# A change to a kernel

A Trainium2 kernel in raw Bass. Each change is traced through the code before it is run; then its result is given, and at the end why.

## The inputs

From the reference program:

~~~python
D_MODEL = 1024
BATCH = 1
SEQ = 512
DEPTH = 1
N_MIXERS = 2
N_ATTN_LAYERS = (DEPTH + N_MIXERS - 1) // N_MIXERS
N_FOURIER_LAYERS = DEPTH // N_MIXERS
N_DIFF_HEADS = 8
DIFF_HEAD_DIM = D_MODEL // N_DIFF_HEADS // 2
DIFF_V_DIM = 2 * DIFF_HEAD_DIM
Q_BLOCK = 128
N_FOURIER_GROUPS = 4
FOURIER_GROUP_DIM = D_MODEL // N_FOURIER_GROUPS
N_EXPERT_GROUPS = 4
EXPERTS_PER_GROUP = 4
N_EXPERTS = N_EXPERT_GROUPS * EXPERTS_PER_GROUP
EXPERT_TOP_K = 2
D_EXPERT = D_MODEL // 2
N_ADA = 6
ADA_INIT_SCALE = 0.5
EPS = 1e-6
DEPTH_2 = 2
N_ATTN_HEADS = 8
HEAD_DIM = D_MODEL // 16
ATTN_DIM = N_ATTN_HEADS * HEAD_DIM
FORGET_BIAS_MEAN = 3.0
POOL_WINDOWS = (2, 4, 8, 16)
N_POOL_GROUPS = len(POOL_WINDOWS)
POOL_GROUP_DIM = D_MODEL // 8
POOL_DIM = N_POOL_GROUPS * POOL_GROUP_DIM
EVEN_IN_DIM = 3 * ATTN_DIM + N_ATTN_HEADS + POOL_DIM
EVEN_MIX_DIM = ATTN_DIM + POOL_DIM
CONV_DIM = D_MODEL
CONV_WIDTH = 31
D_FF = 2816
FFN_CONV_WIDTH = 3
N_EVEN = (DEPTH_2 + 1) // 2
def setup_inputs(seed=0):
    out = dict(first_inputs(seed))
    for name, value in second_inputs(seed + 1).items():
        if name != "x":
            out[name + "_2"] = value
    return out
def setup_inputs(seed=0):
    import zlib
    import numpy as np
    out = dict(_drawn_inputs(seed))
    spreads = {}
    factors = {'norm_mix': 5.969,
     'norm_ffn': 4.306,
     'attn_lam_q1': 200.0,
     'attn_lam_k1': 53.16,
     'attn_lam_q2': 8.0,
     'attn_lam_k2': 8.0,
     'attn_subln': 6.316,
     'router_group_b': 8.0,
     'router_expert_b': 8.0,
     'even_q_norm_g_2': 6.118,
     'even_k_norm_g_2': 4.964,
     'odd_dw_b_2': 3.254,
     'odd_ln_b_2': 6.627,
     'ffn_conv_b_2': 3.172}
    for name, (base, spread) in spreads.items():
        noise = np.random.default_rng([zlib.crc32(name.encode()), seed]).standard_normal(out[name].shape)
        drawn = base * np.exp(spread * noise) if base else spread * noise
        out[name] = __import__('jax').numpy.asarray(drawn.astype(out[name].dtype))
    for name, factor in factors.items():
        out[name] = (out[name] * factor).astype(out[name].dtype)
    return out
~~~

## The kernel

This version passes the check below. Parts that the changes do not touch are left out, as marked.

~~~python
from contextlib import ExitStack
import concourse.bass as bass
from concourse import mybir
F32 = mybir.dt.float32
F32R = mybir.dt.float32r
I32 = mybir.dt.int32
U32 = mybir.dt.uint32
ALU = mybir.AluOpType
ACT = mybir.ActivationFunctionType
AX = mybir.AxisListType
P = 128
T = 512
NT = T // P
D = 1024
KC = D // P
H = 8
DH = 64
NE = 16
NG = 4
# ... lines 20 to 22 left out
FC = FF // P
WIN = (2, 4, 8, 16)
TAPS = 31
SLOTS = 4
AHEAD = 2
# ... lines 28 to 36 left out
POOL_TAPS = 9
# ... lines 38 to 40 left out
class Cols:
    def __init__(self, widths):
        self.at, self.n = {}, 0
        for name, w in widths:
            self.at[name] = (self.n, w)
            self.n += w
    def __getitem__(self, name):
# ... lines 48 to 54 stand in the diff
              ("q_norm", 1), ("k_norm", 1), ("pool_scale", NG), ("odd_norm", KC), ("dw_b", KC),
              ("ln_g", KC), ("ln_b", KC), ("dw_w", KC * TAPS), ("ffn_norm", 2 * KC),
              ("ffn_w", 2 * FC * 2 * 3), ("ffn_b", 2 * FC * 2)])
class Stream:
    def __init__(self, sem, name, src, raw, hi, lo):
# ... lines 60 to 63 left out
        self.used = sem(f"{name}_used")
# ... lines 65 to 70 left out
    def split_hi(self, act, i, c):
        s = c % SLOTS
        act.wait_ge(self.loaded[s], i * 16 + 16 * (c // SLOTS + 1))
        act.wait_ge(self.used, i * SLOTS + (c + 1))
        act.activation(self.hi[:, s, :], self.raw[:, s, :], ACT.Copy).then_inc(self.hi_done, 1)
    def split_lo(self, dve, i, c):
        s = c % SLOTS
        dve.wait_ge(self.hi_done, i * SLOTS + (c + 1))
        dve.tensor_tensor(self.lo[:, s, :], self.raw[:, s, :], self.hi[:, s, :].bitcast(F32),
                          ALU.subtract).then_inc(self.lo_done, 1)
    def ready(self, pe, i, c):
        pe.wait_ge(self.lo_done, i * SLOTS + (SLOTS + c + 1))
    def multiplied(self, eng, i, c):
        eng.wait_ge(self.used, i * SLOTS + (SLOTS + c + 1))
    def parts(self, c, k, n=P):
        s = c % SLOTS
        return self.hi[:, s, k * n:(k + 1) * n], self.lo[:, s, k * n:(k + 1) * n]
class ExpertStream:
    def __init__(self, sem, src, ring, hi, lo, loaded):
# ... lines 90 to 93 left out
        self.used = sem("m_used")
    def load(self, sp, base, i, c):
        sp.wait_ge(self.lo_done, base + (c + 1))
        sp.dma_start(self.ring[:, c], self.src[bass.ds(i, 1), c]).then_inc(self.loaded[c][0], 16)
    def split_hi(self, act, base, lap, c):
        loaded, before = self.loaded[c % RING]
        act.wait_ge(loaded, lap * 16 + (before + 16 * (c // RING + 1)))
        act.wait_ge(self.used, base + (c + 1))
        act.activation(self.hi[c % PARTS_M], self.ring[:, c % RING], ACT.Copy).then_inc(self.hi_done, 1)
    def split_lo(self, dve, base, c):
        dve.wait_ge(self.hi_done, base + (c + 1))
        dve.tensor_tensor(self.lo[c % PARTS_M], self.ring[:, c % RING], self.hi[c % PARTS_M].bitcast(F32),
                          ALU.subtract).then_inc(self.lo_done, 1)
    def ready(self, pe, base, c):
        pe.wait_ge(self.lo_done, base + (RING + c + 1))
    def multiplied(self, eng, base, c):
        eng.wait_ge(self.used, base + (PARTS_M + c + 1))
    def parts(self, c, k, n):
        return self.hi[c % PARTS_M][:, k * n:(k + 1) * n], self.lo[c % PARTS_M][:, k * n:(k + 1) * n]
def build(nc, a, out):
    ctx = ExitStack()
    with ctx:
        def sb(name, shape, dt=F32, stack=ctx):
            return stack.enter_context(nc.sbuf_tensor(name, shape, dt))
        def sem(name):
            return ctx.enter_context(nc.semaphore(name))
        const = sb("const", [P, CONST.n])
        param = sb("param", [P, PARAM.n])
        x = sb("x", [P, KC, T])
        with ExitStack() as st:
            h_hi = sb("h_hi", [P, KC, T], F32R, stack=st)
            h_lo = sb("h_lo", [P, KC, T], F32R, stack=st)
# ... lines 126 to 131 stand in the diff
        mod = sb("mod", [P, 6 * KC])
        scale1 = sb("scale1", [P, KC])
        scale2 = sb("scale2", [P, KC])
        cond = sb("cond", [P, KC])
        gain_e = sb("gain_e", [P, KC])
        scrap = sb("scrap", [P, 1])
        at_p = tmp
# ... lines 139 to 153 left out
        lam_prod = sb("lam_prod", [P, 2])
        lam_exp = sb("lam_exp", [P, 2])
        neg_lam = sb("neg_lam", [P, 2])
        subln = sb("subln", [P, 1])
        o_ssq = sb("o_ssq", [P, NT, H])
        o_std = sb("o_std", [P, NT, H])
# ... lines 160 to 177 stand in the diff
                qk_sq = sb("qk_sq", [P, KC, T], stack=st2)
            c_rows = sb("c_rows", [P, H, T], stack=st)
            v2 = sb("v2", [P, NT, T], stack=st)
            u2 = sb("u2", [P, NG, 16 + T], stack=st)
# ... lines 182 to 209 left out
        with ExitStack() as st:
# ... lines 211 to 235 left out
            m_lo = sb("m_lo", [P, PARTS_M - SLOTS, 1024], F32R, stack=st)
            e_x = [e_x0, sb("e_x1", [P, D], stack=st)]
            e_y = [e_y0, sb("e_y1", [P, D], stack=st)]
        h_dram = nc.dram_tensor("h_dram", (T, D), F32, kind="Internal").ap()
# ... lines 240 to 245 stand in the diff
        def PR(name, i=0, w=None):
            s = PARAM[name]
            return param[:, s] if w is None else param[:, s.start + i:s.start + i + w]
        def PR_at(name, i, per=1, off=0):
            s = PARAM[name]
            at = i * per + (s.start + off)
            return param[:, at:at + 1] if isinstance(i, int) else param[:, bass.ds(at, 1)]
        sa = Stream(sem, "a", a["w_a"], raw, w_hi, w_lo)
# ... lines 254 to 257 left out
        in_ada = [sem(f"in_ada{q}") for q in range(4)]
        fetched = [sem(f"fetched{s}") for s in range(2)]
# ... lines 260 to 264 left out
        ada_step, mod_cols, mod_done = sems("ada_step mod_cols mod_done")
        adb_step = sem("adb_step")
# ... lines 267 to 269 left out
        acc_free, v_out = sems("acc_free v_out")
        lam_step, lam_mm, lam_e = sems("lam_step lam_mm lam_e")
        hd_ready, s_ready, s_free, nm_ready, exp_ready = sems("hd_ready s_ready s_free nm_ready exp_ready")
        r_ready, c_ready, a1_ready, a_ready = sems("r_ready c_ready a1_ready a_ready")
        tr_ready, pt_ready, o_ready, o_copied, o_squared = sems("tr_ready pt_ready o_ready o_copied o_squared")
# ... lines 275 to 300 left out
        def _(sp):
            sp.dma_start(const[:], a["const"]).then_inc(in_const, 16)
# ... lines 303 to 305 left out
            for q in range(4):
                sp.dma_start(ada[:, q], a["ada_a"][q]).then_inc(in_ada[q], 16)
# ... lines 308 to 334 left out
        def _(act):
            norm = [0]
            def rms_square(n, j, k, ready=None, src=x, sem=x_new):
                if ready is not None:
                    act.wait_ge(sem, ready + j + 1)
# ... lines 340 to 343 left out
            def two_squares(ready):
                for j, k in enumerate(LAST_FIRST):
                    if j == KC - 2:
                        sqrt_table()
                    act.wait_ge(x_new, ready + j + 1)
                    for half in range(2):
                        act.wait_ge(sq_free, KC * 2 + 2 * j + half + 1)
                        act.activation(tmp[:, (2 * j + half) % 4], x[:, k], ACT.Square,
                                       scale=PR("norm_final", k, 1) if half else 1.0).then_inc(sq_done, 1)
            def sqrt_table():
                act.activation(scrap[:], C("one"), ACT.Sqrt)
            def rms_squares(n, ready=None, src=x, order=range(KC), sem=x_new):
                for j, k in enumerate(order):
                    rms_square(n, j, k, ready, src, sem)
# ... lines 358 to 363 left out
            def rms_std(n):
                act.wait_ge(sq_free, 4 + KC * (n + 1))
                act.activation(std, ps[:, SSQ, 0:P], ACT.Sqrt, bias=C("eps"), scale=1.0 / D).then_inc(std_done, 1)
            def hi_parts(at, bias=None):
                for k in range(KC):
                    act.wait_ge(t_done, at + k + 1)
                    if bias is None:
                        ins = act.activation(h_hi[:, k], tmp[:, k % 4], ACT.Copy)
                    else:
                        ins = act.activation(h_hi[:, k], tmp[:, k % 4], ACT.Identity, bias=bias(k))
                    ins.then_inc(hhi_done, 1)
            act.wait_ge(in_const, 48)
            act.activation(cond[:], PR("c"), ACT.Silu).then_inc(cond_done, 1)
            act.wait_ge(in_x, 16)
            rms_squares(0)
# ... lines 379 to 401 stand in the diff
                    act.activation(at_p[:, t % 2 * 2 + half], at_p[:, t % 2 * 2 + half], ACT.Exp,
                                   bias=at_nm[:, t % 2, half:half + 1],
                                   accum_out=at_sum[:, t % 2, half:half + 1]).then_inc(exp_ready, 1)
            def evict_turned(i, t):
                act.wait_ge(tr_ready, i * 8 + (2 + t + 1))
                act.wait_ge(o_ready, i * 8 + (t + 1))
                act.activation(at_pt[:, t % 2], ps[:, 4 + t % 2].rearrange("p (k c) -> p k c", k=NT), ACT.Copy)\
                   .then_inc(pt_ready, 1)
            def squares_of_o(i, t):
                act.wait_ge(o_copied, i * 8 + (2 + t + 1))
                act.wait_ge(o_squared, i * 8 + (t + 1))
                act.activation(junk[:, t % 2], o[:, t % NT, bass.ds((i * 2 + t // NT) * P, P)], ACT.Square,
# ... lines 414 to 423 stand in the diff
            exps(0, 0)
            exps(0, 1)
            evict_turned(0, 0)
            with act.Fori(0, H // 2 - 1) as i:
# ... lines 428 to 430 left out
            act.activation(o_std[:], o_ssq[:], ACT.Sqrt, bias=C("eps"), scale=1.0 / P).then_inc(o_std_done, 1)
            for k in range(KC):
                act.wait_ge(o_tr, k + 1)
                act.activation(h_hi[:, k], ps[:, k % 4], ACT.Copy, scale=subln[:, 0:1]).then_inc(hhi_done, 1)
# ... lines 435 to 443 left out
            act.activation(r44[:, 1], r44[:, 0], ACT.Exp).then_inc(route_exp, 1)
            act.wait_ge(route_sel, 2)
            act.activation(r4[:, 9], r4[:, 8], ACT.Exp).then_inc(route_exp, 1)
            act.sem_inc(silu_done, 1)
            act.sem_inc(y_evicted, 1)
            act.wait_ge(rounds_done, 1)
            n_rounds = act.value_load(rounds[0:1, 0:1], min_val=1, max_val=NT)
            def expert_tokens_hi(n):
                act.wait_ge(e_turned, n + 3)
                act.activation(e_hi[:].rearrange("p (b k) c -> p b (k c)", b=2), ps[:, 0:2], ACT.Copy).then_inc(e_hi_done, 1)
# ... lines 454 to 457 left out
            def hidden_hi(n):
                act.wait_ge(hid_turned, n + 2)
                act.activation(hid_hi[:].rearrange("p f c -> p (f c)"), ps[:, 4], ACT.Copy).then_inc(hid_hi_done, 1)
            def evict_y(base, c, n, s):
                sm.multiplied(act, base, c)
                act.wait_ge(y_free, n + 1)
                act.activation(e_y[s][:].rearrange("p (b c) -> p b c", b=2), ps[:, 5:7], ACT.Copy).then_inc(y_evicted, 1)
# ... lines 465 to 496 left out
            act.activation(std, ps[:, SSQ, 0:P], ACT.Sqrt, bias=C("eps"), scale=1.0 / D).then_inc(std_done, 1)
            act.wait_ge(rms_step, 2)
            act.activation(std, rms_t[:, 1], ACT.Sqrt, bias=C("eps")).then_inc(std_done, 1)
            act.sem_inc(q2_done, 2)
            act.wait_ge(w2_in, 32)
            act.activation(wf_hi[:], w_f[:], ACT.Copy).then_inc(wf_hi_done, 1)
# ... lines 503 to 505 left out
            with act.Fori(0, 2) as i:
                for c in range(SLOTS):
                    sb_.split_hi(act, i, c + AHEAD)
                    sb_.multiplied(act, i, c)
                    act.activation(k2[:, bass.ds(i * SLOTS + c, 1)], ps[:, c % 2:c % 2 + 1], ACT.Copy).then_inc(q2_done, 1)
# ... lines 511 to 580 left out
            def ffn_act(f, n, t_at, i0, c0):
                rms_std(n)
                hi_parts(t_at)
                with act.Fori(0, 2 * FC // SLOTS) as it:
                    for c in range(SLOTS):
# ... lines 586 to 589 left out
                        act.activation(tmp[:, c], ps[:, c], ACT.Identity,
                                       scale=PR_at("ffn_w", it, 6, 3 * p + (f * 2 + val) * 3 * FC + 2),
                                       bias=PR_at("ffn_b", it, 2, p + (f * 2 + val) * FC)).then_inc(tap0, 1)
                        if val:
# ... lines 594 to 596 left out
                            act.activation(gv_hi[:, bass.ds(it * 2 + p, 1)], tmp[:, c:c + 1], ACT.Copy).then_inc(ghi_done, 1)
# ... lines 598 to 608 left out
            with act.Fori(0, KC // 2) as it:
                for c in range(SLOTS):
                    sb_.split_hi(act, it + 22, 2 + c + AHEAD)
                    if c % 2:
# ... lines 613 to 617 left out
                        for j in range(PE_TAPS):
                            act.activation(diag[:, p, j], C("ident"), ACT.Copy,
                                           scale=PR_at("dw_w", it, 2 * TAPS, p * TAPS + POOL_TAPS + j))\
                               .then_inc(diag_done, 1)
                        act.wait_ge(glu_done, it * 2 + (2 + p + 1))
                        act.activation(part[:, p], glu[:, p, 0:T], ACT.Copy,
                                       scale=PR_at("dw_w", it, 2 * TAPS, p * TAPS)).then_inc(prod_done, 1)
                        for j in range(1, POOL_TAPS):
                            n = p * (POOL_TAPS - 1) + j - 1
                            act.wait_ge(part_step, it * (2 * POOL_TAPS - 2) + (n + 1))
                            act.activation(prod[:, n % 4], glu[:, p, j:j + T], ACT.Copy,
                                           scale=PR_at("dw_w", it, 2 * TAPS, p * TAPS + j)).then_inc(prod_done, 1)
            rms_squares(7, ready=0, src=conv, sem=centred)
            rms_std(7)
            for k in range(KC):
                act.wait_ge(t_done, 5 * KC + k + 1)
                act.activation(act_out[:, k], tmp[:, k % 4], ACT.Silu, bias=PR("ln_b", k, 1)).then_inc(ln_silu, 1)
                act.wait_ge(ln_silu, k + 1)
                act.activation(h_hi[:, k], act_out[:, k], ACT.Copy).then_inc(hhi_done, 1)
# ... lines 637 to 639 left out
        def _(pe):
# ... lines 641 to 648 left out
            def spread(rows, bank):
                for t in range(NT):
                    last = pe.matmul(ps[:, bank, t * P:(t + 1) * P], C("pick", t * P, P), rows, start=True, stop=True,
                                     skip_group_check=True)
# ... lines 653 to 658 left out
            def parts_made(k, at):
                pe.wait_ge(hlo_done, at + k + 1)
            def product(dst, w, k, first, last, src_hi=None, src_lo=None):
                hi, lo = w
                a_hi = h_hi[:, k] if src_hi is None else src_hi
                a_lo = h_lo[:, k] if src_lo is None else src_lo
                pe.matmul(dst, hi, a_hi, start=first, stop=False, skip_group_check=True)
                pe.matmul(dst, hi, a_lo, start=False, stop=False, skip_group_check=True)
                return pe.matmul(dst, lo, a_hi, start=False, stop=last, skip_group_check=True)
            def product_t(dst, w, k, t, first, last):
                hi, lo = w
                tok = slice(t * P, (t + 1) * P)
                pe.matmul(dst, h_hi[:, k, tok], hi, start=first, stop=False, skip_group_check=True)
                pe.matmul(dst, h_lo[:, k, tok], hi, start=False, stop=False, skip_group_check=True)
                return pe.matmul(dst, h_hi[:, k, tok], lo, start=False, stop=last, skip_group_check=True)
            pe.sem_inc(sa.used, SLOTS)
            pe.sem_inc(sq_free, 4)
            pe.wait_ge(ones_done, 1)
            pe.wait_ge(in_const, 48)
            rms_sums(0)
            pe.wait_ge(ada_step, KC)
            for m in range(2 * KC):
# ... lines 681 to 717 stand in the diff
                    last = pe.matmul(ps[:, t % 2 * 2 + half], hd_qk[d, j, 0, q * P:(q + 1) * P], hd_qk[d, j, 1, :],
                                     start=True, stop=True, skip_group_check=True)
                last.then_inc(s_ready, 1)
            def turn(i, t):
                pe.wait_ge(a_ready, i * 8 + (t + 1))
                pe.wait_ge(pt_ready, i * 8 + (t + 1))
                for k in range(NT):
                    last = pe.transpose(ps[:, 4 + t % 2, k * P:(k + 1) * P], at_p[:, t % 2 * 2, k * P:(k + 1) * P],
                                        C("ident"))
# ... lines 727 to 748 stand in the diff
            scores(0, 1)
            turn(0, 0)
            with pe.Fori(0, H // 2 - 1) as i:
                attention_pe(i, True)
# ... lines 753 to 760 left out
            for i in range(6, 8):
                for c in range(SLOTS):
# ... lines 763 to 770 left out
                    last.then_inc(sa.used, 1)
# ... lines 772 to 798 left out
            def turn_tokens(pair, n, s):
                pe.wait_ge(fetched[s], pair * 16 + (ADB_FETCHED + 16))
# ... lines 801 to 804 left out
            def expert_in(base, c0, bank):
                for b in range(4):
# ... lines 807 to 813 left out
                    last.then_inc(sm.used, 1)
# ... lines 815 to 820 left out
            def expert_down(base, c0, n):
                pe.wait_ge(hid_lo_done, n + 2)
                pe.wait_ge(y_evicted, n + 1)
                for f in range(FEC):
# ... lines 825 to 831 left out
                    last.then_inc(sm.used, 1)
# ... lines 833 to 849 left out
            with pe.Fori(0, n_rounds) as r:
                with pe.Fori(0, NE // 2) as m:
                    for s in range(2):
                        pe.wait_ge(onehot_done, r * NE + m * 2 + (s + 1))
                        for t in range(NT):
                            last = pe.matmul(ps[:, SSQ, bass.ds(m * 8 + s * 4, 4)], onehot[:, s, t],
                                             tok_table[:, t, bass.ds(m * 2 + s, 1)], start=(t == 0), stop=(t == NT - 1),
                                             skip_group_check=True)
# ... lines 858 to 876 left out
            for t in range(NT):
                pe.wait_ge(y_added, t + 1)
                for k in LAST_FIRST:
                    ins = pe.transpose(ps[:, k, t * P:(t + 1) * P], y_tok[:, 0, t, k * P:(k + 1) * P], C("ident"))
# ... lines 881 to 966 left out
            def g_scores(i, t):
# ... lines 968 to 974 left out
                pe.matmul(ps[:, t % 2, q * P:(q + 1) * P], C("ident"), C("causal"), start=False, stop=True,
                          skip_group_check=True).then_inc(g_s, 1)
# ... lines 977 to 1026 left out
            for g in range(NG):
# ... lines 1028 to 1030 left out
                pe.matmul(ps[:, 2 + g % 2], w_pool[:, g], win[:, g, 16:], start=True, stop=True,
                          skip_group_check=True).then_inc(pool_mm, 1)
# ... lines 1033 to 1073 left out
            def chunk_pair(it, first):
                for c in range(SLOTS):
# ... lines 1076 to 1081 left out
                    last.then_inc(sb_.used, 1)
# ... lines 1083 to 1086 left out
            pe.sem_inc(pe_taps, 2)
# ... lines 1088 to 1099 left out
        def _(dve):
            def rms_spread(n, mean=False):
                if mean:
                    dve.wait_ge(sq_free, 4 + KC * (n + 1))
                    dve.tensor_scalar(rstd, ps[:, SSQ, 0:P], 1.0 / D, None, ALU.mult).then_inc(rstd_done, 1)
# ... lines 1105 to 1107 left out
            def normalise(h_at, gain, bias=None):
# ... lines 1109 to 1111 left out
                def lo(k):
                    dve.wait_ge(hhi_done, h_at + k + 1)
                    if bias is None:
                        ins = dve.tensor_tensor(h_lo[:, k], tmp[:, k % 4], h_hi[:, k].bitcast(F32), ALU.subtract)
                    else:
                        ins = dve.scalar_tensor_tensor(out=h_lo[:, k], in0=tmp[:, k % 4], scalar=bias(k),
                                                       in1=h_hi[:, k].bitcast(F32), op0=ALU.add, op1=ALU.subtract)
                    ins.then_inc(hlo_done, 1)
# ... lines 1120 to 1125 left out
            dve.memset(ones[:], 1.0).then_inc(ones_done, 1)
            dve.sem_inc(sa.lo_done, SLOTS)
            dve.sem_inc(s_free, 2)
            dve.sem_inc(o_copied, 2)
# ... lines 1130 to 1134 left out
            for k in range(KC):
                dve.wait_ge(in_ada[k // 2], 16)
                if k == 0:
                    ins = dve.tensor_scalar(ada_acc[:], ada[:, 0, 0], cond[:, 0:1], None, ALU.mult)
                else:
                    dve.wait_ge(ada_step, k)
                    ins = dve.scalar_tensor_tensor(out=ada_acc[:], in0=ada[:, k // 2, k % 2], scalar=cond[:, k:k + 1],
                                                   in1=ada_acc[:], op0=ALU.mult, op1=ALU.add)
                ins.then_inc(ada_step, 1)
            rms_spread(0)
            dve.wait_ge(mod_cols, 1)
            dve.tensor_tensor(mod[:, 0:2 * KC], ps[:, SSQ, 16:16 + 2 * KC], PR("ada_b", 0, 2 * KC), ALU.add)\
               .then_inc(mod_done, 1)
            dve.wait_ge(mod_done, 1)
            dve.scalar_tensor_tensor(out=scale1[:], in0=mod[:, KC:2 * KC], scalar=1.0, in1=PR("norm_mix"),
                                     op0=ALU.add, op1=ALU.mult).then_inc(mod_done, 1)
            dve.wait_ge(mod_done, 2)
            dve.wait_ge(rb_done, 1)
# ... lines 1153 to 1177 stand in the diff
            dve.tensor_scalar(neg_lam[:, 1:2], neg_lam[:, 0:1], LAM_INIT, None, ALU.subtract).then_inc(lam_step, 1)
            dve.tensor_scalar(subln[:], PR("subln"), 1.0 - LAM_INIT, None, ALU.mult).then_inc(lam_step, 1)
# ... lines 1180 to 1186 stand in the diff
                for half in range(2):
                    last = dve.tensor_tensor_reduce(
                        out=at_p[:, t % 2 * 2 + half], in0=ps[:, t % 2 * 2 + half],
                        in1=hd_bias[:, t % 8 // NT, (NT - 1 - q) * P:(NT - 1 - q) * P + T], scale=1.0, scalar=-BIG,
                        op0=ALU.add, op1=ALU.max, accum_out=at_m[:, t % 2, half:half + 1])
                last.then_inc(s_free, 1)
                dve.wait_ge(s_free, i * 8 + (2 + t + 1))
                dve.tensor_scalar(at_nm[:, t % 2], at_m[:, t % 2], -1.0, None, ALU.mult).then_inc(nm_ready, 1)
            def combined(i, t):
# ... lines 1196 to 1199 left out
                dve.tensor_scalar(at_p[:, 2 * s], at_p[:, 2 * s], at_r[:, s, 0:1], None, ALU.mult).then_inc(a1_ready, 1)
                dve.tensor_scalar(at_c[:, s], at_r[:, s, 1:2], neg_lam[:, 1:2], None, ALU.mult).then_inc(c_ready, 1)
                dve.wait_ge(a1_ready, i * 8 + (t + 1))
                dve.wait_ge(c_ready, i * 8 + (t + 1))
                dve.scalar_tensor_tensor(out=at_p[:, 2 * s], in0=at_p[:, 2 * s + 1], scalar=at_c[:, s, 0:1],
# ... lines 1205 to 1218 stand in the diff
            combined(0, 0)
# ... lines 1220 to 1225 stand in the diff
            dve.wait_ge(o_copied, 2 + NT * H)
            for t in range(NT):
                ot = o[:, t].rearrange("p (h c) -> p h c", h=H)
                dve.tensor_tensor(ot, ot, o_r[:, t].unsqueeze(2).broadcast_to([P, H, P]), ALU.mult)\
# ... lines 1230 to 1242 left out
            dve.sem_inc(sm.lo_done, RING)
# ... lines 1244 to 1256 left out
            def link(ins):
                steps[0] += 1
                ins.then_inc(route, 1)
# ... lines 1260 to 1263 left out
            pri = over(C("pri"), 1, T4)
# ... lines 1265 to 1294 left out
            TE = [P, NT, NE]
            tok = over(C("tok"), 2, TE)
# ... lines 1297 to 1311 left out
            dve.tensor_scalar(iota_r[:], C("iota"), 1.0, None, ALU.add).then_inc(iota_done, 1)
# ... lines 1313 to 1556 left out
            dve.sem_inc(conv_done, 4)
            dve.sem_inc(glo_done, 2)
# ... lines 1559 to 1564 left out
            dve.sem_inc(glu_done, 2)
            def at(ap, q):
                return ap[:, q:q + 1] if isinstance(q, int) else ap[:, bass.ds(q, 1)]
            def taps_dve(it, p):
                q = it * 2 + p
                own, fresh = ps[:, 4 + p:5 + p], ps[:, RB:RB + 1]
                for n in range(DVE_TAPS):
# ... lines 1572 to 1576 left out
                    if n == 0:
                        ins = dve.tensor_scalar(fresh, src, w, PR_at("dw_b", it, 2, p), ALU.mult, ALU.add)
                    else:
# ... lines 1580 to 1583 left out
                        ins = dve.scalar_tensor_tensor(out=dst, in0=src, scalar=w, in1=acc, op0=ALU.mult, op1=ALU.add)
                    ins.then_inc(dve_tap, 1)
# ... lines 1586 to 1610 left out
            for k in range(KC):
                dve.tensor_tensor(conv[:, k], conv[:, k], ps[:, RB], ALU.subtract).then_inc(centred, 1)
            rms_spread(7)
            dve.wait_ge(rb_done, 8)
            for k in range(KC + 2):
                if k < KC:
                    if k >= 4:
                        dve.wait_ge(ln_silu, k - 3)
                    dve.scalar_tensor_tensor(out=tmp[:, k % 4], in0=conv[:, k], scalar=PR("ln_g", k, 1), in1=ps[:, RB],
# ... lines 1620 to 1623 left out
                       .then_inc(hlo_done, 1)
            add_projected(26, 2)
            ffn_dve(1, 8, 6 * KC + NG, 28, 2)
        @block.gpsimd
# ... lines 1628 to 1652 stand in the diff
            with pool.Fori(1, H // 2) as i:
                stage_head(i, 0)
                stage_head(i, 1)
            pool.sem_inc(idx_ready, 1)
            pool.sem_inc(y_free, 2)
# ... lines 1658 to 1665 left out
            def gather(r, e, s, copied):
# ... lines 1667 to 1671 left out
                pool.indirect_dma_start(e_x[s][:], None, h_dram, bass.IndirectOffsetOnAxis(ap=src_e[:, s:s + 1], axis=0),
                                        bounds_check=T - 1, oob_is_err=False).then_inc(fetched[s], 16)
# ... lines 1674 to 1706 left out
            def g_stage(i, j, wait=True):
# ... lines 1708 to 1710 left out
                one = (lambda ap, n: ap[:, n]) if isinstance(i, int) else (lambda ap, n: ap[:, bass.ds(n, 1)])
                pool.tensor_copy(hd2_qk[:, j, 0], one(k2, i)).then_inc(g_hd, 1)
                pool.tensor_copy(hd2_qk[:, j, 1], one(k2, i + KC // 2)).then_inc(g_hd, 1)
                pool.tensor_copy(hd2_v[:, j], v2[:, :, bass.ds(i * P, P)]).then_inc(g_hd, 1)
# ... lines 1715 to 1737 left out
            pool.sem_inc(part_done, 2)
            pool.sem_inc(part_step, 4)
# ... lines 1740 to 1748 left out
def columns(v):
    import numpy as np
    return np.ascontiguousarray(np.reshape(v, (-1, P)).T)
def constants():
    import numpy as np
    p = np.arange(P)[:, None]
    c = np.arange(P)[None, :]
    f = np.zeros((P, CONST.n), np.float32)
    f[:, CONST["ident"]] = p == c
    f[:, CONST["before"]] = p < c
    f[:, CONST["upto"]] = p <= c
    f[:, CONST["dist"]] = np.abs(p - (np.arange(2 * T - P)[None, :] - (T - P)))
# ... lines 1761 to 1767 stand in the diff
    f[:, CONST["eps"]] = EPS
    f[:, CONST["half"]] = (p // DH == np.arange(2)) / DH
    f[:, CONST["one"]] = 1.0
    f[:, CONST["pick"]] = np.repeat(p == 32 * np.arange(NT)[None, :], P, 1)
    return f
def by_columns(w):
    k, m = w.shape[0] // P, w.shape[1] // P
    return w.reshape(k, P, m, P).transpose(2, 1, 0, 3).reshape(m, P, k * P)
# ... lines 1776 to 1781 stand in the diff
    dn = [by_rows(down[e], D) for e in range(NE)]
    order = [gu[0]]
    for e in range(1, NE):
        order += [gu[e], dn[e - 1]]
    return np.concatenate(order + [dn[NE - 1]]).reshape(NE, RING, P, 1024)
def pairs(w, n):
    return by_columns(w).reshape(2, n, P, -1).transpose(1, 0, 2, 3).reshape(2 * n, P, -1)
def stream_b(g):
    import numpy as np
# ... lines 1791 to 1795 left out
def kernel(**inputs):
# ... lines 1797 to 1804 left out
    for name, key in (("c", "c"), ("ada_b", "ada_b"), ("norm_mix", "norm_mix"), ("norm_ffn", "norm_ffn"),
                      ("norm_final", "norm_final"), ("subln", "attn_subln"), ("even_norm", "even_norm_g_2"),
                      ("pool_scale", "even_pool_scale_2"), ("odd_norm", "odd_norm_g_2"), ("dw_b", "odd_dw_b_2"),
                      ("ln_g", "odd_ln_g_2"), ("ln_b", "odd_ln_b_2"), ("ffn_norm", "ffn_norm_g_2"),
                      ("ffn_b", "ffn_conv_b_2")):
# ... lines 1810 to 1815 left out
    put("k_norm", np.tile(g["even_k_norm_g_2"][0], 2)[:, None])
    put("dw_w", g["odd_dw_w_2"][0].reshape(TAPS, KC, P).transpose(2, 1, 0).reshape(P, -1))
    put("ffn_w", g["ffn_conv_w_2"].reshape(2, 3, 2 * FC, P).transpose(3, 0, 2, 1).reshape(P, -1))
    w_in = g["attn_w_in"][0]
    ada = g["ada_w"][0].reshape(KC, P, 6, D)
    arrays = {
        "const": constants(),
        "param": par,
        "x": np.ascontiguousarray(g["x"][0].T.reshape(KC, P, T).transpose(1, 0, 2)),
# ... lines 1825 to 1832 stand in the diff
        "w_m": expert_blocks(g["expert_w_gate"][0], g["expert_w_up"][0], g["expert_w_down"][0]),
        "w_pool": np.ascontiguousarray(g["even_w_pool_2"][0].transpose(1, 0, 2)),
        "w_f": np.ascontiguousarray(g["even_w_in_2"][0][:, 3 * T:3 * T + H].reshape(KC, P, H).transpose(1, 0, 2)),
# ... lines 1836 to 1845 left out
~~~

## The check

Each version is built for the chip and then run in the instruction-level simulator with its race detector on. The run must end, and the outputs must be finite and agree with the reference within bounds. A version can fail by a data race, a semaphore race, a deadlock, NaN or inf, wrong values, a read of memory that it has not written, or a refusal by the build. The simulator fills memory that was never written with NaN and refuses most reads of bytes that still belong to an earlier tile.

## Change 1, to the kernel above

~~~diff
--- before.py
+++ after.py
@@ -48,7 +48,7 @@
         a, w = self.at[name]
         return slice(a, a + w)
 CONST = Cols([("ident", P), ("before", P), ("upto", P), ("dist", 2 * T - P), ("causal", P),
-              ("iota", P), ("slope", H), ("qkscale", 2 * H), ("pri", NG), ("tok", NT),
+              ("iota", P), ("slope", H), ("pri", NG), ("tok", NT),
               ("invcount", NG * 16), ("eps", 1), ("half", 2), ("one", 1), ("pick", NT * P)])
 PARAM = Cols([("c", KC), ("ada_b", 6 * KC), ("norm_mix", KC), ("norm_ffn", KC), ("norm_final", KC),
               ("subln", 1), ("lam", 4), ("router_b", NG + NE), ("even_norm", KC), ("b_f", H),
@@ -126,6 +126,8 @@
             raw = sb("raw", [P, SLOTS, 1024], stack=st)
         ring = sb("ring", [P, RING, 1024])
         w_hi = sb("w_hi", [P, SLOTS, 1024], F32R)
+        with ExitStack() as st:
+            ada_acc = sb("ada_acc", [P, 2048], stack=st)
         w_lo = sb("w_lo", [P, SLOTS, 1024], F32R)
         tmp = sb("tmp", [P, 4, T])
         ones = sb("ones", [P, P])
@@ -160,18 +162,15 @@
         o_r = sb("o_r", [P, NT, H])
         with ExitStack() as st:
             ada = sb("ada", [P, 4, 2, 2048], stack=st)
-            ada_acc = sb("ada_acc", [P, 2048], stack=st)
         with ExitStack() as st:
-            qk = sb("qk", [P, 2 * H, T], stack=st)
             v = sb("v", [P, NT, D], stack=st)
-            with ExitStack() as st2:
-                adb = sb("adb", [P, 2, 2 * D], stack=st2)
-                adb_acc = sb("adb_acc", [P, 2, 2 * D], stack=st2)
             hd_qk = sb("hd_qk", [P, 2, 2, T], stack=st)
             hd_v = sb("hd_v", [P, 2, NT, P], stack=st)
             at_pt = sb("at_pt", [P, 2, NT, P], stack=st)
             o = sb("o", [P, NT, D], stack=st)
             hd_bias = sb("hd_bias", [P, 2, 2 * T - P], stack=st)
+            adb_acc = sb("adb_acc", [P, 2, 2 * D], stack=st)
+            adb = sb("adb", [P, 2, 2 * D], stack=st)
         with ExitStack() as st:
             k2 = sb("k2", [P, KC, T], stack=st)
             with ExitStack() as st2:
@@ -240,6 +239,7 @@
         y_dram = nc.dram_tensor("y_dram", (2 * T, D), F32, kind="Internal").ap()
         ps = ctx.enter_context(nc.psum_tensor("ps", [P, 8, T], F32))
         SSQ, RB = 7, 6
+        LAM_AT = T - 2
         def C(name, i=0, w=None):
             s = CONST[name]
             return const[:, s] if w is None else const[:, s.start + i:s.start + i + w]
@@ -379,23 +379,26 @@
             rms_std(0)
             sa.split_hi(act, 0, 0)
             sa.split_hi(act, 0, 1)
-            act.sem_inc(acc_free, 2)
             hi_parts(0, bias=lambda k: mod[:, k:k + 1])
-            with act.Fori(0, 2 * H // SLOTS) as i:
-                for c in range(SLOTS):
-                    sa.split_hi(act, i, c + AHEAD)
-                    sa.multiplied(act, i, c)
-                    act.activation(qk[:, bass.ds(i * SLOTS + c, 1)], ps[:, c % 2:c % 2 + 1], ACT.Copy,
-                                   scale=const[:, bass.ds(i * SLOTS + (c + CONST["qkscale"].start), 1)])\
-                       .then_inc(acc_free, 1)
-            for n in range(2):
-                for c in range(SLOTS):
-                    sa.split_hi(act, 4 + n, c + AHEAD)
-                sa.multiplied(act, 4 + n, SLOTS - 1)
+            def evict_v(n):
+                sa.multiplied(act, n, SLOTS - 1)
                 for t in range(NT):
-                    act.activation(v[:, t, n * T:(n + 1) * T], ps[:, 2 + t], ACT.Copy).then_inc(v_out, 1)
-            act.wait_ge(lam_mm, 1)
-            act.activation(lam_exp[:], ps[:, RB, 0:2], ACT.Exp).then_inc(lam_e, 1)
+                    act.activation(v[:, t, n * T:(n + 1) * T], ps[:, n * NT + t], ACT.Copy).then_inc(v_out, 1)
+            def evict_qk(i, c, j, key, bank):
+                sa.multiplied(act, i, c)
+                act.activation(hd_qk[:, j, key], ps[:, bank], ACT.Copy, scale=1.0 if key else DH ** -0.5)\
+                   .then_inc(acc_free, 1)
+            for c in range(2 * SLOTS + 3):
+                sa.split_hi(act, 0, c + AHEAD)
+                if c == SLOTS:
+                    evict_v(0)
+                if c == 2 * SLOTS:
+                    evict_v(1)
+                    act.wait_ge(lam_mm, 1)
+                    act.activation(lam_exp[:], ps[:, RB, LAM_AT:LAM_AT + 2], ACT.Exp).then_inc(lam_e, 1)
+                if c > 2 * SLOTS:
+                    evict_qk(0, c - 1, 0, c - 1 - 2 * SLOTS, c - 1 - 2 * SLOTS)
+            evict_qk(0, 2 * SLOTS + 2, 1, 0, SSQ)
             def exps(i, t):
                 for half in range(2):
                     act.wait_ge(nm_ready, i * 8 + (t + 1))
@@ -414,10 +417,15 @@
                                accum_out=o_ssq[:, t % NT, bass.ds(i * 2 + t // NT, 1)]).then_inc(o_squared, 1)
             def attention_act(i, more):
                 for t in range(8):
+                    projected = more or t < 2
+                    if more or t + 2 < 8:
+                        exps(i, t + 2)
+                    if projected and t % 2:
+                        evict_qk(i, 11 + t // 2, (1, 0, 0, 1)[t // 2], (1, 0, 1, 0)[t // 2], SSQ)
+                    if projected and not t % 2:
+                        sa.split_hi(act, i, 11 + t // 2 + AHEAD)
                     if more or t + 1 < 8:
                         evict_turned(i, t + 1)
-                    if more or t + 2 < 8:
-                        exps(i, t + 2)
                     squares_of_o(i, t)
             act.sem_inc(pt_ready, 2)
             act.sem_inc(o_squared, 2)
@@ -681,37 +689,46 @@
                 last = pe.matmul(ps[:, SSQ, 16 + m:17 + m], ada_acc[:, m * P:(m + 1) * P], ones[:, 0:1],
                                  start=True, stop=True, skip_group_check=True)
             last.then_inc(mod_cols, 1)
-            with pe.Fori(0, 2 * H // SLOTS) as i:
+            for n in range(2):
                 for c in range(SLOTS):
-                    sa.ready(pe, i, c)
-                    pe.wait_ge(acc_free, i * SLOTS + (c + 1))
-                    for k in range(KC):
-                        if c == 0:
-                            parts_made(k, 0)
-                        last = product(ps[:, c % 2], sa.parts(c, k), k, k == 0, k == KC - 1)
-                    last.then_inc(sa.used, 1)
-            for n in range(2):
-                if n:
-                    pe.wait_ge(v_out, NT)
-                for c in range(SLOTS):
-                    sa.ready(pe, 4 + n, c)
+                    sa.ready(pe, n, c)
                     for k in range(2):
+                        if n == 0:
+                            parts_made(2 * c + k, 0)
                         for t in range(NT):
-                            last = product_t(ps[:, 2 + t], sa.parts(c, k, T), 2 * c + k, t,
+                            last = product_t(ps[:, n * NT + t], sa.parts(c, k, T), 2 * c + k, t,
                                              c == 0 and k == 0, c == SLOTS - 1 and k == 1)
                     last.then_inc(sa.used, 1)
-            pe.wait_ge(adb_step, 2 * KC + 1)
-            for m in range(4 * KC):
-                last = pe.matmul(ps[:, SSQ, 16 + m:17 + m], adb_acc[:, m // (2 * KC), m % (2 * KC) * P:(m % (2 * KC) + 1) * P],
-                                 ones[:, 0:1], start=True, stop=True, skip_group_check=True)
-            last.then_inc(mod_cols, 1)
+            def qk_part(i, c, bank, half):
+                if half == 0:
+                    sa.ready(pe, i, c)
+                    if bank == SSQ:
+                        pe.wait_ge(acc_free, i * SLOTS + (c - 8))
+                for k in range(KC // 2 * half, KC // 2 * (half + 1)):
+                    last = product(ps[:, bank], sa.parts(c, k), k, k == 0, k == KC - 1)
+                if half:
+                    last.then_inc(sa.used, 1)
+            pe.wait_ge(v_out, NT)
+            for bank in range(2):
+                for half in range(2):
+                    qk_part(0, 2 * SLOTS + bank, bank, half)
+            pe.wait_ge(v_out, 2 * NT)
             pe.wait_ge(lam_step, 1)
-            pe.matmul(ps[:, RB, 0:2], ones[0:DH, :], lam_prod[0:DH, :], start=True, stop=True,
+            pe.matmul(ps[:, RB, LAM_AT:LAM_AT + 2], ones[0:DH, :], lam_prod[0:DH, :], start=True, stop=True,
                       skip_group_check=True).then_inc(lam_mm, 1)
+            for half in range(2):
+                qk_part(0, 2 * SLOTS + 2, SSQ, half)
+            def late_columns(m0):
+                for m in range(m0, m0 + 2 * KC):
+                    last = pe.matmul(ps[:, SSQ, 16 + m:17 + m],
+                                     adb_acc[:, m // (2 * KC), m % (2 * KC) * P:(m % (2 * KC) + 1) * P],
+                                     ones[:, 0:1], start=True, stop=True, skip_group_check=True)
+                if m0:
+                    last.then_inc(mod_cols, 1)
             def scores(i, t):
                 j, q = t % 8 // NT, t % NT
                 if q == 0:
-                    pe.wait_ge(hd_ready, i * 8 + 4 * (t // NT + 1))
+                    pe.wait_ge(acc_free, i * 4 + (2 * (t // NT) + 2))
                 pe.wait_ge(s_free, i * 8 + (t + 1))
                 for half in range(2):
                     d = slice(half * DH, (half + 1) * DH)
@@ -727,22 +744,28 @@
                 last.then_inc(tr_ready, 1)
             def values(i, t):
                 j = t // NT
+                if t % NT == 0:
+                    pe.wait_ge(hd_ready, i * 4 + 2 * (j + 1))
                 pe.wait_ge(pt_ready, i * 8 + (2 + t + 1))
                 pe.wait_ge(o_copied, i * 8 + (t + 1))
                 for k in range(NT):
-                    last = pe.matmul(ps[:, 6 + t % 2, 0:P], at_pt[:, t % 2, k], hd_v[:, j, k],
+                    last = pe.matmul(ps[:, RB, t % 2 * P:(t % 2 + 1) * P], at_pt[:, t % 2, k], hd_v[:, j, k],
                                      start=(k == 0), stop=(k == NT - 1), skip_group_check=True)
                 last.then_inc(o_ready, 1)
             def attention_pe(i, more):
                 for t in range(8):
                     if more or t + 2 < 8:
                         scores(i, t + 2)
+                    if more or t < 2:
+                        qk_part(i, 11 + t // 2, SSQ, t % 2)
                     if more or t + 1 < 8:
                         turn(i, t + 1)
                     values(i, t)
-            pe.wait_ge(v_out, 2 * NT)
-            pe.wait_ge(mod_done, 3)
-            pe.wait_ge(lam_e, 1)
+                    if not more and t in (4, 5):
+                        if t == 4:
+                            pe.wait_ge(acc_free, 2 * H)
+                            pe.wait_ge(adb_step, 2 * KC)
+                        late_columns(2 * KC * (t - 4))
             pe.sem_inc(tr_ready, 2)
             pe.sem_inc(o_ready, 2)
             scores(0, 0)
@@ -1153,25 +1176,22 @@
             normalise(0, lambda k: scale1[:, k:k + 1], bias=lambda k: mod[:, k:k + 1])
             for c in range(AHEAD):
                 sa.split_lo(dve, 0, c)
-            dve.memset(adb_acc[:], 0.0).then_inc(adb_step, 1)
-            for j in range(2):
-                with dve.Fori(0, 2) as i:
-                    for c in range(SLOTS):
-                        sa.split_lo(dve, i + 2 * j, c + AHEAD)
-                        dve.wait_ge(fetched[c % 2], i * 32 + (64 * j + 16 * (c // 2 + 1)))
-                        dve.wait_ge(adb_step, i * SLOTS + (KC * j + c + 1))
-                        dve.scalar_tensor_tensor(out=adb_acc[:, j], in0=adb[:, c % 2],
-                                                 scalar=cond[:, bass.ds(i * SLOTS + c, 1)], in1=adb_acc[:, j],
-                                                 op0=ALU.mult, op1=ALU.add).then_inc(adb_step, 1)
-            with dve.Fori(4, 6) as i:
-                for c in range(SLOTS):
-                    sa.split_lo(dve, i, c + AHEAD)
-            dve.wait_ge(mod_cols, 2)
-            dve.tensor_tensor(mod[:, 2 * KC:6 * KC], ps[:, SSQ, 16:16 + 4 * KC], PR("ada_b", 2 * KC, 4 * KC), ALU.add)\
-               .then_inc(mod_done, 1)
-            dve.wait_ge(mod_done, 3)
-            dve.scalar_tensor_tensor(out=scale2[:], in0=mod[:, 4 * KC:5 * KC], scalar=1.0, in1=PR("norm_ffn"),
-                                     op0=ALU.add, op1=ALU.mult).then_inc(mod_done, 1)
+            def late_row(n):
+                j, k = n // KC, n % KC
+                dve.wait_ge(fetched[n % 2], 16 * (n // 2 + 1))
+                if k == 0:
+                    ins = dve.tensor_scalar(adb_acc[:, j], adb[:, n % 2], cond[:, 0:1], None, ALU.mult)
+                else:
+                    dve.wait_ge(adb_step, n)
+                    ins = dve.scalar_tensor_tensor(out=adb_acc[:, j], in0=adb[:, n % 2], scalar=cond[:, k:k + 1],
+                                                   in1=adb_acc[:, j], op0=ALU.mult, op1=ALU.add)
+                ins.then_inc(adb_step, 1)
+            n = 0
+            for c in range(2 * SLOTS + 3):
+                sa.split_lo(dve, 0, c + AHEAD)
+                for _ in range(2 if c % 2 else 1):
+                    late_row(n)
+                    n += 1
             dve.wait_ge(lam_e, 1)
             dve.tensor_tensor(neg_lam[:, 0:1], lam_exp[:, 1:2], lam_exp[:, 0:1], ALU.subtract).then_inc(lam_step, 1)
             dve.wait_ge(lam_step, 3)
@@ -1180,7 +1200,7 @@
             dve.wait_ge(lam_step, 5)
             def biased(i, t):
                 q = t % NT
-                dve.wait_ge(hd_ready, i * 8 + 4 * (t // NT + 1))
+                dve.wait_ge(hd_ready, i * 4 + 2 * (t // NT + 1))
                 dve.wait_ge(s_ready, i * 8 + (t + 1))
                 dve.wait_ge(tr_ready, i * 8 + (t + 1))
                 dve.memset(carrier[:, t % 2:t % 2 + 1], 0.0)
@@ -1205,14 +1225,16 @@
                                          in1=at_p[:, 2 * s], op0=ALU.mult, op1=ALU.add).then_inc(a_ready, 1)
             def copy_o(i, t):
                 dve.wait_ge(o_ready, i * 8 + (2 + t + 1))
-                dve.tensor_copy(o[:, t % NT, bass.ds((i * 2 + t // NT) * P, P)], ps[:, 6 + t % 2, 0:P])\
+                dve.tensor_copy(o[:, t % NT, bass.ds((i * 2 + t // NT) * P, P)], ps[:, RB, t % 2 * P:(t % 2 + 1) * P])\
                    .then_inc(o_copied, 1)
             def attention_dve(i, more):
                 for t in range(8):
+                    if more or t + 2 < 8:
+                        biased(i, t + 2)
                     if more or t + 1 < 8:
                         combined(i, t + 1)
-                    if more or t + 2 < 8:
-                        biased(i, t + 2)
+                    if (more or t < 2) and not t % 2:
+                        sa.split_lo(dve, i, 11 + t // 2 + AHEAD)
                     copy_o(i, t)
             biased(0, 0)
             biased(0, 1)
@@ -1220,6 +1242,12 @@
             with dve.Fori(0, H // 2 - 1) as i:
                 attention_dve(i, True)
             attention_dve(H // 2 - 1, False)
+            dve.wait_ge(mod_cols, 2)
+            dve.tensor_tensor(mod[:, 2 * KC:6 * KC], ps[:, SSQ, 16:16 + 4 * KC], PR("ada_b", 2 * KC, 4 * KC), ALU.add)\
+               .then_inc(mod_done, 1)
+            dve.wait_ge(mod_done, 3)
+            dve.scalar_tensor_tensor(out=scale2[:], in0=mod[:, 4 * KC:5 * KC], scalar=1.0, in1=PR("norm_ffn"),
+                                     op0=ALU.add, op1=ALU.mult).then_inc(mod_done, 1)
             dve.wait_ge(o_std_done, 1)
             dve.reciprocal(o_r[:], o_std[:]).then_inc(o_r_done, 1)
             dve.wait_ge(o_r_done, 1)
@@ -1628,25 +1656,19 @@
         def _(pool):
             def settle(slot):
                 return pool.tensor_tensor(pool_carrier[:, slot:slot + 1], C("one"), C("one"), ALU.mult)
-            pool.wait_ge(ada_step, KC)
-            pool.wait_ge(mod_cols, 1)
+            pool.wait_ge(in_ada[3], 16)
             for n in range(2 * KC):
                 if n >= 2:
-                    pool.wait_ge(adb_step, n)
+                    pool.wait_ge(adb_step, n - 1)
                 pool.dma_start(adb[:, n % 2], a["ada_b4"][n]).then_inc(fetched[n % 2], 16)
             def stage_head(i, j, wait=True):
                 h = i * 2 + j
                 if wait:
                     pool.wait_ge(o_ready, i * 8 + (2 + 4 * (j - 1)))
-                one = (lambda ap, n: ap[:, n]) if isinstance(i, int) else (lambda ap, n: ap[:, bass.ds(n, 1)])
-                pool.tensor_copy(hd_qk[:, j, 0], one(qk, h)).then_inc(hd_ready, 1)
-                pool.tensor_copy(hd_qk[:, j, 1], one(qk, h + H)).then_inc(hd_ready, 1)
                 pool.tensor_copy(hd_v[:, j], v[:, :, bass.ds(h * P, P)]).then_inc(hd_ready, 1)
                 pool.tensor_tensor(hd_bias[:, j], C("dist"),
                                    const[:, bass.ds(h + CONST["slope"].start, 1)].broadcast_to([P, 2 * T - P]),
                                    ALU.mult).then_inc(hd_ready, 1)
-            pool.wait_ge(adb_step, 2 * KC + 1)
-            pool.wait_ge(acc_free, 2 + 2 * H)
             pool.wait_ge(v_out, 2 * NT)
             stage_head(0, 0, wait=False)
             stage_head(0, 1, wait=False)
@@ -1761,7 +1783,6 @@
     f[:, CONST["causal"]] = np.where(c <= p, 0.0, -BIG)
     f[:, CONST["iota"]] = c
     f[:, CONST["slope"]] = -2.0 ** (-8.0 * np.arange(1, H + 1) / H)
-    f[:, CONST["qkscale"]] = np.repeat([DH ** -0.5, 1.0], H)
     f[:, CONST["pri"]] = NG - np.arange(NG)
     f[:, CONST["tok"]] = p + P * np.arange(NT)
     f[:, CONST["invcount"]] = np.concatenate([1.0 / np.minimum(np.arange(1, 17), w) for w in WIN])
@@ -1776,6 +1797,9 @@
 def by_rows(w, n):
     r = 1024 // n
     return w.reshape(-1, r, P, n).transpose(0, 2, 1, 3).reshape(-1, P, 1024)
+def by_heads(q, k):
+    import numpy as np
+    return np.stack([by_columns(q), by_columns(k)], 1).reshape(2 * H, P, -1)
 def expert_blocks(gate, up, down):
     import numpy as np
     gu = [np.concatenate([by_rows(gate[e], FE), by_rows(up[e], FE)]) for e in range(NE)]
@@ -1825,8 +1849,8 @@
         "ada_a": np.ascontiguousarray(ada[:, :, 0:2].reshape(4, 2, P, 2 * D).transpose(0, 2, 1, 3)),
         "ada_b4": np.ascontiguousarray(ada[:, :, 2:6].reshape(KC, P, 2, 2 * D).transpose(2, 0, 1, 3)
                                        .reshape(2 * KC, P, 2 * D)),
-        "w_a": np.concatenate([by_columns(w_in[:, :2 * D]), by_rows(w_in[:, 2 * D:2 * D + T], T),
-                               by_rows(w_in[:, 2 * D + T:], T), by_columns(g["attn_w_out"][0])])
+        "w_a": np.concatenate([by_rows(w_in[:, 2 * D:2 * D + T], T), by_rows(w_in[:, 2 * D + T:], T),
+                               by_heads(w_in[:, :D], w_in[:, D:2 * D]), by_columns(g["attn_w_out"][0])])
                  .reshape(-1, SLOTS, P, 1024),
         "w_r": np.concatenate([g["router_group_w"][0], g["router_expert_w"][0].reshape(D, NE)], 1)
                  .reshape(KC, P, NG + NE).transpose(1, 0, 2).copy(),
~~~

### Trace

1. The diff, hunk by hunk.
 - `CONST` loses `qkscale` (16 columns).
 - `ada_acc` (8 KiB) moves under `w_lo`.
 - `qk` goes. `adb_acc` and `adb` now follow `hd_bias`.
 - `LAM_AT = 510` is new.
 - ACT: v is evicted first from banks 0..7, then `evict_qk` fills `hd_qk` directly. Attention order changes.
 - PE: v, then `qk_part` in banks 0, 1 and SSQ (7), `late_columns`, and `values` in RB (6) at two column ranges.
 - DVE: `late_row`, new `split_lo` places, `copy_o` from RB, late `mod` and `scale2`.
 - Pool: earlier adb loads, two `hd_ready` increments per head.
 - Host: `by_heads`, new `w_a` order.

2. Space, per partition. v 16, hd_qk 8, hd_v 4, at_pt 4, o 16, hd_bias 7, adb_acc 16, adb 16: 87 KiB. Before: qk 32 + v 16 + 39 = 87. No growth. `ada` covers 0..64 KiB, `adb` 71..87, so early loads cannot touch `ada`. `adb_acc` (55..71) overlaps it, but DVE reaches `late_row` only after `dve.wait_ge(mod_cols, 1)`, which PE raises after `ada_step` KC. `ada_acc` lies under `w_lo` slots 0 and 1; the first `split_lo` stands after the same wait. Closed.

3. Host order. Chunks 0..7 are v, 8..23 are q0,k0,q1,k1,..., 24..31 the output weights: 32 as before. `np.stack(...,1)` gives that interleave.

4. adb loads. DMA n waits `adb_step` n-1, which `late_row(n-2)` raises, the last reader of slot n%2. `late_row(n)` waits 16*(n//2+1). Six even c give one row, five odd give two: 16 rows. PE waits `adb_step` 16. Each slot has one DMA in flight, and `fetched` still ends at 128. Closed.

5. Projection start. ACT splits 0, 1, then 2..12. Split 6 needs `used` 7 (chunk 2 done); `evict_v(0)` needs 8. Chunks 4..7 write banks 4..7: are RB and SSQ still being read? Chunk 4 needs `lo_done` from DVE after `normalise`, which follows the `mod` read and the RB reads. PE waits `v_out` 4 before banks 0, 1 and `v_out` 8 before bank 6. Lambda: PE waits `lam_step` 1, and chunk 9's `lo_done` is further along on DVE; `lam_exp` follows `lam_mm`. The lines that make `lam_prod` are left out. Chunk 10 waits `acc_free` 2, raised by the two evictions of chunks 8 and 9. No cycle.

6. Attention projection. At i, t pairs take chunks 4i+11..4i+14. Chunk 11 is head 2i+1's key (j=1,key=1), then next q (0,0), k (0,1), q (1,0): agrees with the tuples. Overwriting `hd_qk[:,0,0]` at t=3 waits for chunk 4i+12, issued after `scores(i,3)` at t=1. At t=7, `scores(i,7)` was issued at t=5. Each SSQ write waits `acc_free` 4i+c-8, so the earlier eviction is complete. `scores(i,4)` waits 4i+4, chunk 4i+11's eviction. For i=3, chunk 23 ends at t=1 with `acc_free` 16, and `late_columns` waits for 16. Splits end at chunk 25 (i=3, t=0), two ahead of chunk 24. Closed.

7. Other waits. `hd_ready` is 2 per head, 4 per i; `values` now waits 4i+2(j+1) and `biased` likewise. `stage_head(i,0)` waits `o_ready` 8i-2, that is values(i-1,3). Is there a cycle from moving `exps` and `biased` forward? `biased(t+2)` needs turn(t), issued in PE's iteration t-1, and scores(t+2) at the head of iteration t. No cycle. Hidden waits on `acc_free` cannot be checked; its start value of 2 is gone.

8. `values` and `copy_o`. Formerly banks 6 and 7; now `ps[:, RB, t % 2 * P:...]`, both in bank 6. The wait `pe.wait_ge(o_copied, i * 8 + (t + 1))` with a start of 2 orders values(t) after copy_o(t-2) only. Can values(t+1) write bank 6 while DVE reads it in copy_o(t)? The Trainium skill's PSUM page says a TensorE write and a VectorE read in one bank and quadrant collide even at disjoint columns, with no arbitration.

9. In the loop another chain helps. PE issues turn(t+2) before values(t+1), and turn(t+2) waits `a_ready` t+3, from `combined(t+2)`. On DVE, combined(t+2) stands in iteration t+1, after copy_o(t). The page states that VectorE's queue is strict FIFO, so copy_o(t) precedes. The boundary holds too: turn(i,8) is issued before values(i,7) when `more` is true.

10. The last call has `more` False. At t=7 `turn` is skipped, so values(3,7) has only these waits: `pt_ready` 34, `o_copied` 32. `o_copied` 32 means 30 copies, the last being copy_o(3,5). `pt_ready` 34 means evict_turned(3,7), which ACT issues in iteration 6 before squares_of_o(3,6), and whose own wait `o_ready` 32 reaches values(3,5). So nothing orders copy_o(3,6) (columns 0:128) with values(3,7) (columns 128:256).

11. Do they meet in time? turn(3,7) precedes values(3,6) on PE. While values(3,6) runs its four matmuls, ACT evicts the turned tile, about 172+512 cycles. When values(3,6) ends, copy_o(3,6) is DVE's next instruction and values(3,7) is PE's next. Both start about together on bank 6, all quadrants. The bytes are disjoint, so a check by bytes alone would stay silent; a check by bank would not.

12. Other bank pairs. Scores use 0..3, turn 4 and 5, projections 7. Lambda's read of bank 6 precedes evict_turned(0,0) on ACT, hence values(0,0). `late_columns` in SSQ is read only after `mod_cols` 2. The old wait on `lam_e` is covered by these; the one on `mod_done` guarded bank 7, which `values` no longer writes.

13. Weighing. Counts, overlays and order of weights close. One fault remains: at the tail of attention, PE's values(3,7) and DVE's copy_o(3,6) share bank 6 with no order between them, and their times coincide. The forecast is a PSUM bank conflict; the doubt is whether disjoint columns are held against it.

Verdict before the run: it fails with a data race (chance of passing: 45 in 100).

### Result

The version failed with a data race.

~~~text
PsumBankConflict: PSUM bank conflict (core 0): DVE READ(ps) and the earlier PE WRITE(ps) both use PSUM bank 6, partitions 0-31, and nothing orders them: the earlier instruction is PE instruction #981 and engine DVE is only synchronized with PE instructions through #977.
Prior Instruction I-3375 :  PE Matmult out=[dt.float32@ps_set+3200:[[4096, 128], [1, 128]]] in=[dt.float32@hd_v_set+896:[[1024, 128], [1, 128]], dt.float32@at_pt_set+896:[[1024, 128], [1, 128]]] start_tensor_calc=False stop_tensor_calc=True tile_size=(128, 128) tile_position=(0, 0)  update:S[o_ready]++1
Current Instruction I-7754 : DVE TensorCopy wait:S[o_ready]>=33 out=[dt.float32@o_set+2944:[[4096, 128], [1, 128]]] in=[dt.float32@ps_set+3072:[[4096, 128], [1, 128]]]  update:S[o_copied]++1
~~~

## Trying a fix

Steps 8 to 11 found this fault. The `DVE TensorCopy` waiting for `o_ready` 33 is copy_o(3,6); the PE write at `ps_set+3200`, PE #981, is the last matmul of values(3,7). DVE is synchronized only through #977. `values` must wait for the preceding copy.

~~~diff
--- before.py
+++ after.py
@@ -748,5 +748,5 @@
                     pe.wait_ge(hd_ready, i * 4 + 2 * (j + 1))
                 pe.wait_ge(pt_ready, i * 8 + (2 + t + 1))
-                pe.wait_ge(o_copied, i * 8 + (t + 1))
+                pe.wait_ge(o_copied, i * 8 + (t + 2))
                 for k in range(NT):
                     last = pe.matmul(ps[:, RB, t % 2 * P:(t % 2 + 1) * P], at_pt[:, t % 2, k], hd_v[:, j, k],
~~~

With its start of 2, `o_copied` reaches 8i+t+2 exactly when copy_o(t-1) is complete, so values(3,7) waits for 33. The first call waits for 2 and passes. copy_o(t-1) needs only values(t-1) and PE work issued before it, so no cycle arises, and inside the loop the order already held. No space changes. The remaining doubt is a fault after attention, in lines left out. Chance of passing: 88 in 100.

The patched version passed the check.

The run confirms that the higher count closes the reported pair without a deadlock in the simulator; the patched version was not run on a chip. It cures the fault and keeps the move to bank 6, giving up the overlap of values(3,7) with copy_o(3,6). The cause's "must wait" holds only while both outputs share a bank. No other printed place needs the mend.

## Why change 1 failed

The deciding rule is on the Trainium skill's PSUM page: a TensorE write and a VectorE read in one bank and quadrant collide even at disjoint columns. Before the change `values` alternated over banks 6 and 7, so `pe.wait_ge(o_copied, i * 8 + (t + 1))` guarded the reuse of each bank, two trips later, and was enough. A chip would be harmed whenever the two accesses overlap in time.

The trace in hindsight. Steps 8 to 10 decided it; they name exactly the reported pair, and their wait counts recompute.

Step 6, "two ahead of chunk 24", is wrong: split 25 is two ahead of chunk 23.

Step 12, "projections 7", omits that chunks 8 and 9 use banks 0 and 1; the scores' wait for `acc_free` 2 covers them.

Step 11's "Both start about together" was a guess: 684 ACT cycles are 570 ns, against about 220 ns for four 128-column matmuls at the warm bf16 rate; the matmuls here are float32, so that figure need not be theirs. The message shows missing order, not timing.

The first result settles the doubt in step 13: the checker holds disjoint columns of one bank against the pair. The making of `lam_prod` and unseen `acc_free` waits rested on left-out lines; the patched version passed with those lines unchanged.

To carry over. When two alternating PSUM buffers are folded into one bank and share a quadrant, check the write of each trip against the other engine's read of the trip before it, and repeat the check in the peeled last call, where a step that ordered them by chance may be missing.
